# A change to a kernel

A Trainium2 kernel in raw Bass. Each change is traced through the code before it is run; then its result is given, and at the end why.

## The inputs

From the reference program:

~~~python
D_MODEL = 1024
BATCH = 1
SEQ = 256
DEPTH = 2
CHUNK = 64
Q_BLOCK = 128
N_MIXERS = 2
EPS = 1e-6
A_HEADS = 8
A_LAT = 128
IDX_HEADS = 8
IDX_DIM = 64
TOPK_MAX = 256
A_Q_COLS = A_HEADS * A_LAT
A_IN_COLS = A_Q_COLS + A_LAT + IDX_HEADS * IDX_DIM + IDX_DIM + IDX_HEADS
B_HEADS = D_MODEL // 256
B_DK = D_MODEL // B_HEADS
B_DV = 2 * B_DK
B_IN_COLS = 2 * D_MODEL + 2 * (B_HEADS * B_DV)
ROPE_BASE = 10000.0
D_FF = 2816
CONV_W = 3
N_A = (DEPTH + N_MIXERS - 1) // N_MIXERS
N_B = DEPTH // N_MIXERS
DEPTH_2 = 1
D_INNER = 2 * D_MODEL
SSD_HEAD_DIM = 64
SSD_HEADS = D_INNER // SSD_HEAD_DIM
SSD_GROUPS = 4
SSD_HEADS_PER_GROUP = SSD_HEADS // SSD_GROUPS
SSD_STATE = 128
CONV_WIDTH = 4
CHUNK_2 = 128
XBC_WIDTH = D_INNER + 2 * SSD_GROUPS * SSD_STATE
DT_MIN = 0.001
DT_MAX = 0.1
POOL_WINDOWS = (2, 4, 8, 16)
POOL_GROUPS = len(POOL_WINDOWS)
POOL_WIDTH = D_MODEL
POOL_GROUP_WIDTH = POOL_WIDTH // POOL_GROUPS
N_BRANCHES = 2
D_FF_2 = 4 * D_MODEL
N_MOD = 6
NORM_EPS = 1e-5
def setup_inputs(seed=0):
    out = dict(first_inputs(seed))
    for name, value in second_inputs(seed + 1).items():
        if name != "x":
            out[name + "_2"] = value
    return out
def setup_inputs(seed=0):
    import zlib
    import numpy as np
    out = dict(_drawn_inputs(seed))
    spreads = {}
    factors = {'a_q_g': 8.0,
     'a_k_g': 7.49,
     'b_out_g': 5.631,
     'f_conv_b': 4.674,
     'b_ada_2': 3.62,
     'norm_mix_w_2': 2.911,
     'conv_b_2': 36.677,
     'd_skip_2': 156.948,
     'ssd_norm_w_2': 5.224,
     'norm_mlp_w_2': 3.694}
    for name, (base, spread) in spreads.items():
        noise = np.random.default_rng([zlib.crc32(name.encode()), seed]).standard_normal(out[name].shape)
        drawn = base * np.exp(spread * noise) if base else spread * noise
        out[name] = __import__('jax').numpy.asarray(drawn.astype(out[name].dtype))
    for name, factor in factors.items():
        out[name] = (out[name] * factor).astype(out[name].dtype)
    return out
~~~

## The kernel

This version passes the check below. Parts that the changes do not touch are left out, as marked.

~~~python
from contextlib import ExitStack
import numpy as np
import concourse.bass as bass
from concourse import mybir
F32 = mybir.dt.float32
F32R = mybir.dt.float32r
BF16 = mybir.dt.bfloat16
ALU = mybir.AluOpType
ACT = mybir.ActivationFunctionType
AX = mybir.AxisListType
P = 128
SEQ, DM = 256, 1024
NT = DM // P
NB = SEQ // P
FF_PAIRS = 2816 // P
MLP_TILES = 4 * DM // P
HEADS_A, LAT, IDX_DIM, TOPK = 8, 128, 64, 64
HEADS_B = 4
GROUPS, GROUP_HEADS, SSD_HEADS, SSD_P = 4, 8, 32, 64
EPS_A, EPS_B = 1e-6, 1e-5
# ... lines 21 to 27 stand in the diff
S_AOUT = S_AIN + 14
S_FFN0 = S_AOUT + NT
S_B = S_FFN0 + 3 * FF_PAIRS
S_BOUT = S_B + 12 * HEADS_B
S_FFN1 = S_BOUT + 2 * NT
# ... lines 33 to 51 left out
_widths = [("ident", P), ("ones", P), ("halves", 2), ("dup", P), ("cos", SEQ), ("sin", SEQ), ("decay", HEADS_B * SEEN),
           ("admit", SEEN), ("tri", SEEN), ("ramp", 4 * 16)]
# ... lines 54 to 57 left out
def val(base, it=None, step=0):
# ... lines 59 to 61 left out
        self.eng, self.sem, self.n, self.it, self.per = eng, sem, 0, None, 0
# ... lines 63 to 67 left out
        self.it, self.per, self.start = it, per, self.n
    def leave(self, turns):
        assert self.n - self.start == self.per, (self.n - self.start, self.per)
        self.n, self.it, self.per = self.start + self.per * turns, None, 0
def build(nc, x, stream, ada, c_rows, params, consts, out):
    ctx = ExitStack()
    with ctx:
        def sb(name, shape, dt=F32):
            return ctx.enter_context(nc.sbuf_tensor(name, shape, dt))
        def sem(name):
            return ctx.enter_context(nc.semaphore(name))
        w_raw = sb("w_raw", [P, RING, SLAB])
        w_hi = sb("w_hi", [P, RING, SLAB], F32R)
# ... lines 81 to 93 stand in the diff
        inv_tok = sb("inv_tok", [P, NB])
        par, con = sb("par", [P, PARAMS]), sb("con", [P, CONSTS])
        rs_var, rs_root, rs_t = (sb(f"rs_{n}", [P, 24]) for n in ("var", "root", "t"))
        table_probe = sb("table_probe", [P, 7])
        diag = sb("diag", [P, 4, P])
        row_y, row_t = (diag[:, 2 * i:2 * i + 2].rearrange("p b t -> p (b t)") for i in range(2))
        eps_col = sb("eps_col", [P, 2])
        eps_cols = {EPS_A: eps_col[:, 0:1], EPS_B: eps_col[:, 1:2]}
        mod = sb("mod", [P, 48])
        eff_scale = sb("eff_scale", [P, 2, NT])
        arena = sb("arena", [P, ARENA])
        ps = ctx.enter_context(nc.psum_tensor("ps", [P, 8, 512], F32))
        top = [0]
        def area(*shape):
            n = int(np.prod(shape))
            piece = arena[:, top[0]:top[0] + n]
            top[0] += n
            assert top[0] <= ARENA, top[0]
            names = " ".join(f"d{i}" for i in range(len(shape)))
            if len(shape) == 1:
                return piece
            return piece.rearrange(f"p ({names}) -> p {names}", **{f"d{i}": s for i, s in enumerate(shape)})
# ... lines 116 to 121 left out
        w_landed = [sem(f"w_landed{i}") for i in range(RING)]
        w_hi_ready, w_lo_ready = sem("w_hi_ready"), sem("w_lo_ready")
        w_used = sem("w_used")
# ... lines 125 to 144 left out
        def split_hi(act, s, it=None, ds=0):
            act.wait_ge(w_landed[s % RING], val(16 * (s // RING + 1), it, 16 * ds // RING))
            if s >= RING:
                act.wait_ge(w_used, val(s - RING + 1, it, ds))
            act.activation(w_hi[:, s % RING], w_raw[:, s % RING], ACT.Copy).then_inc(w_hi_ready, 1)
        def split_lo(dve, s, it=None, ds=0):
            dve.wait_ge(w_hi_ready, val(s + 1, it, ds))
            dve.tensor_tensor(w_lo[:, s % RING], w_raw[:, s % RING], w_hi[:, s % RING].bitcast(F32),
                              ALU.subtract).then_inc(w_lo_ready, 1)
        def slab_ready(pe, s, it=None, ds=0):
            pe.wait_ge(w_lo_ready, val(s + 1, it, ds))
        def mm3(pe, o, wh, wl, xh, xl, start, stop, shared=False):
            pe.matmul(o, wh, xh, start=start, stop=False, skip_group_check=shared)
            pe.matmul(o, wh, xl, start=False, stop=False, skip_group_check=shared)
            return pe.matmul(o, wl, xh, start=False, stop=stop, skip_group_check=shared)
        def slab_gemm(pe, s, o, hi, lo, it=None, ds=0, first=True, last=True, each=None):
            slab_ready(pe, s, it, ds)
            for k in range(NT):
                if each:
                    each(k)
                t = slice(k * P, (k + 1) * P)
                mm = mm3(pe, o, w_hi[:, s % RING, t], w_lo[:, s % RING, t], hi[:, k], lo[:, k],
                         first and k == 0, last and k == NT - 1)
            mm.then_inc(w_used, 1)
        def two_slabs(pe, s, outs, hi, lo, each):
            slab_ready(pe, s + 1)
            for k in range(NT):
                each(k)
                t = slice(k * P, (k + 1) * P)
                for i, o in enumerate(outs):
                    n = (s + i) % RING
                    mm = mm3(pe, o, w_hi[:, n, t], w_lo[:, n, t], hi[:, k], lo[:, k], k == 0, k == NT - 1)
                    if k == NT - 1:
                        mm.then_inc(w_used, 1)
        def both_slab(pe, s, bank, both, it=None, ds=0, first=True, last=True):
# ... lines 180 to 184 left out
            mm.then_inc(w_used, 1)
        def down_slab(pe, s, hi, lo, first, last, it=None, ds=0, tiles=range(NT)):
# ... lines 187 to 194 left out
            if m == NT - 1:
                mm.then_inc(w_used, 1)
# ... lines 197 to 211 left out
        def add_squares(dve, i, j, n, base):
            dve.wait_ge(sq_added, base)
            dve.tensor_tensor(sq[:, i:i + n].rearrange("p m t -> p (m t)"), sq[:, i:i + n].rearrange("p m t -> p (m t)"),
                              sq[:, j:j + n].rearrange("p m t -> p (m t)"), ALU.add).then_inc(sq_added, 1)
# ... lines 216 to 226 left out
        def add_four(dve, n, per, it):
            for i, width in enumerate((2, 1)):
                dve.wait_ge(sq_added, val(n + i, it, per))
                dve.tensor_tensor(sq[:, 0:width].rearrange("p m t -> p (m t)"), sq[:, 0:width].rearrange("p m t -> p (m t)"),
                                  sq[:, width:2 * width].rearrange("p m t -> p (m t)"), ALU.add).then_inc(sq_added, 1)
        def ready(s, base):
            def wait_on(pe):
                def each(k):
                    pe.wait_ge(s, base + k + 1)
# ... lines 236 to 255 left out
        def row_root(act, r, sums, at, bank, n, eps, it=None):
            act.wait_ge(sums, at)
            act.activation(row_y, ps[:, bank, 0:SEQ], ACT.Abs_reciprocal_sqrt, bias=eps_cols[eps], scale=1.0 / n).then_inc(root_ready, 1)
        def row_inv(dve, step, r, bank, n, eps, o, done, it=None):
# ... lines 260 to 262 left out
            dve.scalar_tensor_tensor(out=o, in0=row_t, scalar=1.5, in1=row_y, op0=ALU.add, op1=ALU.mult).then_inc(done, 1)
        def load_root_table(act, v):
            act.activation(table_probe[:, v:v + 1], ones[:, 0:1], ACT.Abs_reciprocal_sqrt).then_inc(act_step, 1)
        def act_inv(act, v):
            act_root(act, RS[v], NB)
            act.wait_ge(spread_ready, 1)
            act.activation(inv[:, :], ps[:, sum_bank(v), SEQ:2 * SEQ], ACT.Copy).then_inc(inv_ready, 1)
# ... lines 270 to 273 left out
        def vec_inv(dve, step, v, eps):
            dve.wait_ge(sum_ready, v + 1)
            dve.tensor_scalar(rs_var[:, 0:NB], token_sums(sum_bank(v)), 1.0 / DM, eps, ALU.mult, ALU.add).then_inc(var_ready, 1)
# ... lines 277 to 279 left out
        def act_prep_pair(act, v, j, g):
            for m in (2 * j, 2 * j + 1):
                if g:
                    act.wait_ge(res_ready, NT * v + m + 1)
                    act.activation(a_hi[:, m], res[:, m], ACT.Copy, scale=pcol(g, m)).then_inc(a_hi_ready, 1)
            act.wait_ge(res_ready, NT * v + 2 * j + 2)
            act.activation(sq[:, 2 * j:2 * j + 2], res[:, 2 * j:2 * j + 2], ACT.Square).then_inc(sq_ready, 2)
        def act_prep(act, v, m, g):
            act.wait_ge(res_ready, NT * v + m + 1)
            act.activation(a_hi[:, m], res[:, m], ACT.Copy, scale=pcol(g, m)).then_inc(a_hi_ready, 1)
            square(act, v, m)
        def square(act, v, m):
            act.wait_ge(res_ready, NT * v + m + 1)
            act.activation(sq[:, m], res[:, m], ACT.Square).then_inc(sq_ready, 1)
        def vec_prep(dve, v, m, g):
            dve.wait_ge(a_hi_ready, NT * v + m + 1)
            dve.scalar_tensor_tensor(out=a_lo[:, m], in0=res[:, m], scalar=pcol(g, m), in1=a_hi[:, m].bitcast(F32),
                                     op0=ALU.mult, op1=ALU.subtract).then_inc(a_ready, 1)
        def hi_ahead(act, s, it=None, ds=0):
            if s < SLABS:
                split_hi(act, s, it, ds)
        def lo_ahead(dve, s, it=None, ds=0):
            if s < SLABS:
                split_lo(dve, s, it, ds)
        def out_pe(pe, s0, two, hi, lo, taken, base, each=(None, None)):
# ... lines 305 to 319 left out
        def out_vec(dve, s0, per, v, g, first_dot):
            for m in range(NT):
# ... lines 322 to 324 left out
                dve.wait_ge(w_used, s0 + per * (m + 1))
                dve.tensor_tensor(res[:, m], res[:, m], ps[:, 4 + (m + 2) % 4, 0:SEQ], ALU.add).then_inc(res_ready, 1)
# ... lines 327 to 337 left out
        top[0] = ada_base
# ... lines 339 to 348 left out
        def dot(dve, i, o, it=None, loads=0):
            dve.wait_ge(ada_landed[DOT_BUF[i]], val(16 * DOT_LOAD[i], it, 16 * loads))
            dve.tensor_tensor_reduce(ada_raw[:, DOT_BUF[i]], ada_raw[:, DOT_BUF[i]], cond_row, 1.0, 0.0,
                                     ALU.mult, ALU.add, o).then_inc(dot_done, 1)
        top[0] = 0
        x_tok = area(NB, DM)
        top[0] = 0
# ... lines 356 to 360 left out
        rel = area(2, 512)
        w_idx = area(NB, HEADS_A)
        score, work, pick = area(SEEN), area(SEEN), area(SEEN)
        best = area(NB, 8)
# ... lines 365 to 371 stand in the diff
        best_ready, replaced = sem("best_ready"), sem("replaced")
        a_out_f = sem("a_out_f")
        eps_ready = sem("eps_ready")
        idle_ready, x_in_2, par_in_2, ones_in, admit_in = (sem(n) for n in ("idle_ready", "x_in_2", "par_in_2", "ones_in", "admit_in"))
# ... lines 376 to 391 left out
        def attention_pe(pe):
# ... lines 393 to 487 left out
            def logits(h):
# ... lines 489 to 491 left out
                pe.matmul(ps[:, 4 + h % 2, P:SEEN], q_f[:, h, P:SEQ], k_n[:, :], start=True, stop=True).then_inc(logit_ready, 1)
# ... lines 493 to 499 left out
            def weigh(h):
# ... lines 501 to 506 left out
                pe.matmul(o[:, P:SEQ], c_tok[:, 1], prob_t[:, h % 2, SEQ:SEEN], start=False, stop=True).then_inc(o_ready, 1)
# ... lines 508 to 803 left out
        top[0] = 0
        up, conv = area(2, 2, SEQ), area(2, 2, SEQ)
        gate, glu = area(2, SEQ), area(2, SEQ)
        f = {n: sem(f"ffn_{n}") for n in ("up_out", "tap", "conv", "gate", "glu", "hi", "operand")}
# ... lines 808 to 900 left out
        def ffn_vec(dve, step, L, s0, v, next_gain):
# ... lines 902 to 904 left out
            def evict(p, half, s, it, ds):
                dve.wait_ge(w_used, val(s + half + 1, it, ds))
                dve.tensor_tensor(up[:, p % 2, half], ps[:, 6 - 2 * (p % 2) + half, 0:SEQ], inv[:, :], ALU.mult).then_inc(f["up_out"], 1)
            def taps(p, half, it):
                dve.wait_ge(f["tap"], val(2 * FF_PAIRS * L + 2 * p + half + 1, it, 2 * UNROLL))
# ... lines 910 to 913 left out
                dve.scalar_tensor_tensor(out=t[:, 2:SEQ], in0=u[:, 0:SEQ - 2], scalar=prm(p, 3 * half, it),
                                         in1=t[:, 2:SEQ], op0=ALU.mult, op1=ALU.add).then_inc(f["conv"], 1)
# ... lines 916 to 919 left out
            def low(p, it=None):
                dve.wait_ge(f["hi"], val(FF_PAIRS * L + p + 1, it, UNROLL))
                dve.tensor_tensor(b_lo[:, p % 4], glu[:, p % 2], b_hi[:, p % 4].bitcast(F32), ALU.subtract).then_inc(f["operand"], 1)
# ... lines 923 to 975 left out
            if L == 1:
                dve.tensor_tensor(mod[:, :], mod[:, :], pcol("b_ada", n=ADA_TILES), ALU.add).then_inc(mod_ready, 1)
# ... lines 978 to 985 left out
        def down_sum(dve, end, j, used):
            if j < 3:
                dve.wait_ge(down_done, 3 * end + j + 1)
            else:
                dve.wait_ge(w_used, used)
        def add_down(dve, used, v, g, end):
            for j in range(NT // 2):
                down_sum(dve, end, j, used)
                dve.tensor_tensor(res[:, 2 * j:2 * j + 2].rearrange("p m t -> p (m t)"), res[:, 2 * j:2 * j + 2].rearrange("p m t -> p (m t)"),
                                  ps[:, j, :], ALU.add).then_inc(res_ready, 2)
# ... lines 996 to 1004 left out
        DOT_AT = (2, 4, 5, 6, 8, 9)
        assert len(DOT_AT) == HEAD_DOTS
        top[0] = 0
        cos_i, sin_i = area(SEQ), area(SEQ)
# ... lines 1009 to 1015 stand in the diff
        assert top[0] <= ada_base
        g_taken, ret_taken = sem("g_taken"), sem("ret_taken")
        rot_ready, qk_ready, decayed_ready, v_ready = (sem(n) for n in ("rot_ready", "qk_ready", "decayed_ready", "v_ready"))
        ret_ready, ret_sq, ret_sum, ret_inv = (sem(n) for n in ("ret_ready", "ret_sq", "ret_sum", "ret_inv"))
        g_silu, y_ready, y_hi, y_operand = sem("g_silu"), sem("y_ready"), sem("y_hi"), sem("y_operand")
        def retention_pe(pe):
            def v_slab(s, i, it):
                slab_ready(pe, s, it, HEAD)
                for kk in range(2):
                    k = 2 * i + kk
                    w = slice(kk * 512, (kk + 1) * 512)
                    for b in range(NB):
                        t = slice(b * P, (b + 1) * P)
                        mm = mm3(pe, ps[:, 4 + b, :], a_hi[:, k, t], a_lo[:, k, t], w_hi[:, s % RING, w], w_lo[:, s % RING, w],
                                 k == 0, k == NT - 1)
                mm.then_inc(w_used, 1)
# ... lines 1032 to 1038 left out
            def weigh(h, it):
                pe.wait_ge(decayed_ready, per_head(1, 1, h, it))
                pe.wait_ge(v_ready, per_head(2, 2, h, it))
                for e in range(4):
# ... lines 1043 to 1046 left out
                    pe.matmul(o[:, P:SEQ], v_tok[:, 1, c], decayed[:, SEQ:SEEN], start=False, stop=True).then_inc(ret_ready, 1)
            def sums(h, it):
                pe.wait_ge(sq_added, per_head(ADDED_RET + 2, 2, h, it))
                pe.matmul(ps[:, 7, 0:SEQ], ones, sq[:, 0], start=True, stop=True).then_inc(ret_sum, 1)
# ... lines 1051 to 1076 left out
            def tile_of(n):
                def each(k):
                    pe.wait_ge(y_operand, n + k + 1)
                return each
            out_pe(pe, S_BOUT, True, b_hi, b_lo, res_ready, 3 * NT, (tile_of(0), tile_of(NT)))
        def retention_act(act):
            def head(h, it=None):
# ... lines 1084 to 1086 left out
                for j in range(12):
# ... lines 1088 to 1091 left out
                    if j == 7:
                        act.wait_ge(w_used, val(s + 1, it, HEAD))
                        for b in range(NB):
                            act.activation(v_tok[:, b], ps[:, 4 + b, :], ACT.Copy, scale=inv_tok[:, b:b + 1]).then_inc(v_ready, 1)
                    if j == 9:
                        for i in range(2):
                            act.wait_ge(ret_ready, per_head(2 * i + 2, 4, h, it))
                            act.activation(sq[:, 2 * i:2 * i + 2].rearrange("p m t -> p (m t)"), ps[:, 4 + i, :], ACT.Square).then_inc(ret_sq, 1)
# ... lines 1100 to 1103 left out
                for e in range(4):
                    act.wait_ge(y_ready, per_head(e + 1, 4, h, it))
                    o = slice(e, e + 1) if it is None else bass.ds(it * 4 + 4 * h + e, 1)
                    act.activation(b_hi[:, o].rearrange("p a t -> p (a t)"), y_b[:, e], ACT.Copy).then_inc(y_hi, 1)
# ... lines 1108 to 1111 left out
        def retention_vec(dve, step):
            add_pairs(dve, 2)
            def tables():
# ... lines 1115 to 1118 left out
                dve.tensor_tensor(cos_i, const("cos", SEQ), inv[:, :], ALU.mult).then_inc(g_taken, 1)
                dve.tensor_tensor(sin_i, const("sin", SEQ), inv[:, :], ALU.mult).then_inc(ret_taken, 1)
                dve.wait_ge(ret_taken, 1)
            def head(h, it=None):
                def rotary(o, bank, used):
                    dve.wait_ge(w_used, val(used, it, HEAD))
# ... lines 1125 to 1128 left out
                    dve.tensor_tensor(o[:, 1], turn_t[:, 2], turn_t[:, 3], ALU.add).then_inc(rot_ready, 1)
                for j in range(12):
# ... lines 1131 to 1152 left out
                    if j >= 8:
                        dve.wait_ge(w_used, val(s + 1, it, HEAD))
                        dve.tensor_tensor(g_b[:, j - 8], ps[:, j - 8, 0:SEQ], inv[:, :], ALU.mult).then_inc(g_taken, 1)
                dve.wait_ge(ret_inv, per_head(1, 1, h, it))
                def y_lo(e):
                    dve.wait_ge(y_hi, per_head(e + 1, 4, h, it))
                    o = slice(e, e + 1) if it is None else bass.ds(it * 4 + 4 * h + e, 1)
                    dve.tensor_tensor(b_lo[:, o].rearrange("p a t -> p (a t)"), y_b[:, e],
                                      b_hi[:, o].bitcast(F32).rearrange("p a t -> p (a t)"), ALU.subtract).then_inc(y_operand, 1)
                d = FFN_DOTS + HEAD_DOTS * h
                dve.wait_ge(dot_done, val(d + HEAD_DOTS, it, HEAD_DOTS))
                step(dve.tensor_copy(mod[:, d:d + HEAD_DOTS] if it is None else mod[:, bass.ds(it * HEAD_DOTS + d, HEAD_DOTS)], head_dots[:, 0:HEAD_DOTS]))
# ... lines 1165 to 1179 left out
            step.leave(HEADS_B - 1)
            out_vec(dve, S_BOUT, 2, 3, "ffn_g1", FFN_DOTS + HEAD_DOTS * HEADS_B)
        top[0] = 0
        gained = area(NT, SEQ)
# ... lines 1184 to 1190 stand in the diff
            def gain(m):
                act.wait_ge(res_ready, NT * 4 + m + 1)
                act.activation(gained[:, m], res[:, m], ACT.Copy, scale=eff_scale[:, 0, m:m + 1]).then_inc(gained_ready, 1)
            act.wait_ge(mod_ready, 2)
# ... lines 1195 to 1199 left out
            for m in range(NT):
                act.wait_ge(scaled_ready, m + 1)
                act.activation(a_hi[:, m], gained[:, m], ACT.Identity, bias=mix_shift(m)).then_inc(a_hi_ready, 1)
        def mod_vec(dve, step):
            dve.wait_ge(mod_ready, 1)
            for n, (gain_col, col) in MOD.items():
                ins = dve.scalar_tensor_tensor(out=eff_scale[:, n - 4], in0=mod[:, col + NT:col + 2 * NT], scalar=1.0, in1=pcol(gain_col, n=NT),
                                               op0=ALU.add, op1=ALU.mult)
# ... lines 1208 to 1210 left out
            def scale(m):
                dve.wait_ge(gained_ready, m + 1)
                dve.tensor_tensor(gained[:, m], gained[:, m], inv[:, :], ALU.mult).then_inc(scaled_ready, 1)
            def low(m):
                dve.wait_ge(a_hi_ready, NT * 4 + m + 1)
                dve.scalar_tensor_tensor(out=a_lo[:, m], in0=gained[:, m], scalar=mix_shift(m), in1=a_hi[:, m].bitcast(F32),
                                         op0=ALU.add, op1=ALU.subtract).then_inc(a_ready, 1)
# ... lines 1218 to 1221 left out
                    scale(m + 2)
                low(m)
        GRP = 12
        top[0] = 0
# ... lines 1226 to 1232 stand in the diff
        y_f = y_seen[:, 0:4 * SEQ].rearrange("p (a t) -> p a t", a=4)
        seen = [y_seen[:, c:c + SEEN] for c in (4 * SEQ, 4 * SEQ + SEEN, 0, SEEN)]
        cum_rows = nc.dram_tensor("cum_rows", (GROUPS, GROUP_HEADS * SEQ), F32, kind="Internal").ap()
        cum_all = c_hi.bitcast(F32)
        cb = area(SEEN)
# ... lines 1238 to 1241 left out
        top[0] = tail + 2 * 512
# ... lines 1243 to 1245 left out
        top[0] = tail
        gates = area(2 * NT, SEQ)
        top[0] = 0
# ... lines 1249 to 1271 left out
        def ssd_pe(pe):
# ... lines 1273 to 1298 left out
            def tail_sums(g, it):
                pe.wait_ge(sq_added, in_group(ADDED_SSD + 2, 2, g, it))
                pe.matmul(ps[:, 5, 0:SEQ], ones, sq[:, 0], start=True, stop=True).then_inc(ysum_ready, 1)
            def group(g, it=None):
# ... lines 1303 to 1355 left out
                def inside(work, at):
                    def each(k):
                        if k == at:
                            work()
# ... lines 1360 to 1385 left out
            def pools():
                for a in range(2):
# ... lines 1388 to 1396 left out
                    mm.then_inc(w_used, 1)
            for m in range(2 * NT):
# ... lines 1399 to 1406 left out
                slab_gemm(pe, gate_at(m), ps[:, m % 4, 0:SEQ], a_hi, a_lo)
# ... lines 1408 to 1411 left out
            def merge_tile(m, it=None):
# ... lines 1413 to 1415 left out
                if m < NT - 1:
# ... lines 1417 to 1419 left out
                    both_slab(pe, s + 2, bank + 1, c_both[:, :, :, 0:SEQ], it, 6)
                else:
                    slab_gemm(pe, s, ps[:, bank, 0:SEQ], b_hi, b_lo, last=False)
                    slab_gemm(pe, s + 1, ps[:, bank, 0:SEQ], b_hi[:, NT:2 * NT], b_lo[:, NT:2 * NT], first=False)
                    slab_gemm(pe, s + 2, ps[:, bank + 1, 0:SEQ], c_hi, c_lo)
            with pe.Fori(0, NT // 2 - 1) as it:
                for m in range(2):
                    merge_tile(m, it)
            for m in range(NT - 2, NT):
                merge_tile(m)
# ... lines 1430 to 1436 stand in the diff
            def tail(j, g, it):
                if j == 1:
                    act.wait_ge(yz_ready, in_group(1, 1, g, it))
                    act.activation(sq[:, 0:4], z_s, ACT.Square).then_inc(ysq_ready, 1)
                if j == 3:
                    row_root(act, RS_SSD + g, ysum_ready, in_group(1, 1, g, it), 5, 512, EPS_B, it)
                if j == 6:
                    act.wait_ge(yn_ready, in_group(1, 1, g, it))
                    o = slice(4 * g, 4 * g + 4) if it is None else bass.ds(it * 4 + 4 * g, 4)
                    act.activation(b_hi[:, o], y_f, ACT.Copy).then_inc(yhi_ready, 1)
            def group(g, it=None):
# ... lines 1448 to 1450 left out
                def used(j):
                    act.wait_ge(w_used, val(S_GRP + GRP * g + j + 1, it, GRP))
# ... lines 1453 to 1455 left out
                def gaps(k):
                    for b in range(NB):
                        c = slice(0, SEQ) if b == 0 else slice(SEQ, SEEN)
                        h = GROUP_HEADS * g + k
                        h = slice(h, h + 1) if it is None else bass.ds(it * GROUP_HEADS + h, 1)
# ... lines 1461 to 1481 left out
                for j in range(GRP):
# ... lines 1483 to 1502 left out
                    elif j < 10:
                        act.activation(z_s[:, j - 6], ps[:, j % 4, 0:SEQ], ACT.Copy).then_inc(z_done, 1)
                    else:
                        o = u_f[:, 2 * g + j - 10] if it is None else u_f[:, bass.ds(it * 2 + 2 * g + j - 10, 1)].rearrange("p a t -> p (a t)")
                        act.activation(o, ps[:, j % 4, 0:SEQ], ACT.Copy).then_inc(u_done, 1)
# ... lines 1508 to 1512 left out
            def pools():
                for a in range(2):
                    hi_ahead(act, S_POOL + a + 4)
                    act.wait_ge(w_used, S_POOL + a + 1)
# ... lines 1517 to 1520 left out
                    act.activation(c_hi[:, 4 * a:4 * a + 4], sq[:, 4 * a:4 * a + 4], ACT.Copy).then_inc(pw_hi, 1)
            for m in range(2 * NT):
# ... lines 1523 to 1526 left out
                act.wait_ge(w_used, gate_at(m) + 1)
# ... lines 1528 to 1530 left out
                if m - 1 in POOL_AT:
                    g = POOL_AT.index(m - 1)
                    act.wait_ge(pooled_ready, g + 1)
                    act.activation(c_hi[:, 2 * g:2 * g + 2], win_of(g), ACT.Copy).then_inc(pooled_hi, 1)
            def merge_tile(m, it=None):
                for n in range(3):
                    split_hi(act, S_MERGE + 3 * m + n + 4, it, 6)
                if m < NT - 1:
                    act.wait_ge(w_used, val(S_MERGE + 3 * m + 3, it, 6))
                    for n in range(2):
                        ins = act.activation(low_part[:, m % 2, n], ps[:, 2 * (m % 2) + n, SEQ:2 * SEQ], ACT.Copy)
                    ins.then_inc(low_parts, 1)
                act.wait_ge(merged_ready, val(m + 1, it, 2))
                o = a_hi[:, m] if it is None else a_hi[:, bass.ds(it * 2 + m, 1)].rearrange("p a t -> p (a t)")
                act.activation(o, merged[:, m % 2], ACT.Copy).then_inc(merged_hi, 1)
# ... lines 1546 to 1551 left out
            for m in range(NT):
                hi_ahead(act, S_WOUT + m + 4)
                act.wait_ge(res_ready, NT * 5 + m + 1)
                act.activation(c_hi[:, m], res[:, m], ACT.Copy, scale=eff_scale[:, 1, m:m + 1]).then_inc(a_hi_ready, 1)
# ... lines 1556 to 1558 left out
        def ssd_vec(dve, step):
            mod_vec(dve, step)
            lo_ahead(dve, S_DT + 2)
            h = slice(0, SSD_HEADS)
            dve.wait_ge(w_used, S_DT + 1)
            dve.tensor_scalar(dt_x[h], ps[h, 4, 0:SEQ], pcol("dt_bias", 0, SSD_HEADS), None, ALU.add).then_inc(dt_x_ready, 1)
# ... lines 1565 to 1571 stand in the diff
                step(dve.tensor_copy(dt_s, ps[:, 5, 0:2 * SSD_HEADS]))
                dve.scalar_tensor_tensor(out=dt_e, in0=dt_s, scalar=-1.0, in1=dt_s, op0=ALU.mult, op1=ALU.max).then_inc(dt_x_ready, 1)
            def softplus():
                dt = dt_tok.rearrange("p b h -> p (b h)")
                dve.wait_ge(dt_e_ready, 1)
                step(dve.tensor_scalar(dt_z, dt_e, 2.0, None, ALU.add))
# ... lines 1578 to 1581 left out
                for n in range(13, 1, -2):
                    step(dve.scalar_tensor_tensor(out=dt, in0=dt, scalar=1.0 / n, in1=dt_e, op0=ALU.add, op1=ALU.mult))
                step(dve.scalar_tensor_tensor(out=dt, in0=dt, scalar=1.0, in1=dt_z, op0=ALU.add, op1=ALU.mult))
                step(dve.tensor_scalar(dt, dt, 2.0, None, ALU.mult))
                dve.scalar_tensor_tensor(out=dt, in0=dt_s, scalar=0.0, in1=dt, op0=ALU.max, op1=ALU.add).then_inc(dt_x_ready, 1)
# ... lines 1587 to 1593 left out
            def skip(t, g, it):
                dve.wait_ge(y_done, in_group(4 * (t // 2) + 4, 8, g, it))
                step(dve.scalar_tensor_tensor(out=cv[:, 2 + t], in0=cv[:, 2 + t], scalar=prm(30 + t, g, it),
                                              in1=ps[:, 4 if t // 2 else 7, (t % 2) * SEQ:(t % 2 + 1) * SEQ], op0=ALU.mult, op1=ALU.add))
            def tail(j, g, it):
# ... lines 1599 to 1614 left out
                if j == 7:
                    dve.wait_ge(yhi_ready, in_group(1, 1, g, it))
                    o = slice(4 * g, 4 * g + 4) if it is None else bass.ds(it * 4 + 4 * g, 4)
                    dve.tensor_tensor(b_lo[:, o], y_f, b_hi[:, o].bitcast(F32), ALU.subtract).then_inc(yssd_ready, 1)
            def group(g, it=None):
                def heads_of(c, n=1):
                    return slice(c, c + n) if it is None else bass.ds(it * GROUP_HEADS + GROUP_HEADS * g + c, n)
                def gaps(k):
# ... lines 1623 to 1628 left out
                    for b in range(NB):
                        c = slice(0, SEQ) if b == 0 else slice(SEQ, SEEN)
                        dve.tensor_scalar(seen[k % 4][:, c], cum_all[:, k, b * P:SEQ], cum_tok[:, b, heads_of(k)], 0.0,
                                          ALU.subtract, ALU.min).then_inc(gap_ready, 1)
# ... lines 1633 to 1636 left out
                for j in range(GRP):
# ... lines 1638 to 1661 left out
                    if j == 7:
                        dve.wait_ge(cb_masked, in_group(1, 1, g, it))
                        for b in range(NB):
                            dve.wait_ge(x_turned, in_group(b + 1, 2, g, it))
                            dve.tensor_tensor(x_tok2[:, b].rearrange("p (h d) -> p h d", h=GROUP_HEADS),
                                              ps[:, 5 + b, :].rearrange("p (h d) -> p h d", h=GROUP_HEADS),
                                              dt_tok[:, b, heads_of(0, GROUP_HEADS)].unsqueeze(2).broadcast_to((P, GROUP_HEADS, SSD_P)), ALU.mult).then_inc(x_tok_ready, 1)
# ... lines 1669 to 1692 left out
            def pool(g):
# ... lines 1694 to 1712 left out
                dve.scalar_tensor_tensor(out=cur, in0=cur, scalar=0.5 ** (g + 1), in1=u, op0=ALU.mult, op1=ALU.subtract).then_inc(pooled_ready, 1)
                dve.wait_ge(pooled_ready, g + 1)
            def pooled_lo(g):
                dve.wait_ge(pooled_hi, g + 1)
                dve.tensor_tensor(c_lo[:, 2 * g:2 * g + 2], win_of(g), c_hi[:, 2 * g:2 * g + 2].bitcast(F32), ALU.subtract).then_inc(pooled_operand, 1)
                dve.wait_ge(pooled_operand, g + 1)
            def pools():
                for a in range(2):
                    lo_ahead(dve, S_POOL + a + 3)
                    dve.wait_ge(pw_hi, a + 1)
                    dve.tensor_tensor(c_lo[:, 4 * a:4 * a + 4], sq[:, 4 * a:4 * a + 4], c_hi[:, 4 * a:4 * a + 4].bitcast(F32),
                                      ALU.subtract).then_inc(pw_operand, 4)
# ... lines 1725 to 1736 left out
            def merge_tile(m, it=None):
# ... lines 1738 to 1749 left out
                else:
                    dve.wait_ge(w_used, S_MERGE + 3 * m + 3)
# ... lines 1752 to 1755 left out
                dve.tensor_tensor(merged[:, u], part[:, u, 0], part[:, u, 1], ALU.add).then_inc(merged_ready, 1)
                dve.wait_ge(merged_hi, val(m + 1, it, 2))
                lo, hi = (x[:, m] if it is None else x[:, bass.ds(it * 2 + m, 1)].rearrange("p a t -> p (a t)") for x in (a_lo, a_hi.bitcast(F32)))
                dve.tensor_tensor(lo, merged[:, u], hi, ALU.subtract).then_inc(merged_operand, 1)
# ... lines 1760 to 1766 left out
            def lower(m):
                dve.wait_ge(a_hi_ready, NT * 5 + m + 1)
                dve.scalar_tensor_tensor(out=c_lo[:, m], in0=res[:, m], scalar=eff_scale[:, 1, m:m + 1], in1=c_hi[:, m].bitcast(F32),
                                         op0=ALU.mult, op1=ALU.subtract).then_inc(a_ready, 1)
            for m in range(NT):
                dve.wait_ge(w_used, S_WOUT + m + 1)
                dve.scalar_tensor_tensor(out=res[:, m], in0=ps[:, 4 + (m + 2) % 4, 0:SEQ], scalar=mod[:, 2 * NT + m:2 * NT + m + 1], in1=res[:, m],
                                         op0=ALU.mult, op1=ALU.add).then_inc(res_ready, 1)
# ... lines 1775 to 1781 left out
        top[0] = 0
        up_m, relu, hidden = area(3, SEQ), area(3, SEQ), area(3, SEQ)
        up_shift = area(4)
# ... lines 1785 to 1788 left out
        up_out, relu_ready, hidden_ready, hidden_hi, hidden_operand = (
            sem(n) for n in ("up_out", "relu_ready", "hidden_ready", "hidden_hi", "hidden_operand"))
# ... lines 1791 to 1794 left out
        def up_at(n):
            return S_MLP + (n if n < 2 else 2 * n - 2)
        def down_at(n):
            return S_MLP + (2 * n + 3 if n < MLP_TILES - 2 else MLP_TILES + n)
        def tile_of(n):
# ... lines 1800 to 1811 stand in the diff
                if b == NB - 1:
                    mm.then_inc(w_used, 1)
            def down(n, it=None):
                pe.wait_ge(hidden_operand, val(n + 1, it, 3))
                slab_ready(pe, down_at(n), it, 6)
                for b in range(NB):
                    down_block(n, b, it)
            def turn_res(r):
                b, half = r // 2, r % 2
                for m in range(4):
                    mm = pe.transpose(ps[:, r, m * P:(m + 1) * P], res[:, 4 * half + m, b * P:(b + 1) * P], ident)
                mm.then_inc(turned, 1)
            pe.wait_ge(shift_ready, 1)
            pe.wait_ge(res_ready, 6 * NT - 1)
            up_tile(0, each=ready(a_ready, 5 * NT)(pe))
# ... lines 1827 to 1845 left out
            for n in range(MLP_TILES - 4, MLP_TILES):
                pe.wait_ge(hidden_operand, n + 1)
                slab_ready(pe, down_at(n))
# ... lines 1849 to 1851 left out
        def mlp_act(act):
            def relu_of(n, it=None):
                act.wait_ge(up_out, val(n + 1, it, 3))
                if n >= 3:
                    act.wait_ge(hidden_ready, val(n - 2, it, 3))
                act.activation(relu[:, n % 3], up_m[:, n % 3], ACT.Relu, bias=up_shift[:, n % 3:n % 3 + 1]).then_inc(relu_ready, 1)
            def high(n, it=None):
# ... lines 1859 to 1865 stand in the diff
            def tile(n, it=None):
                hi_ahead(act, up_at(n) + 4, it, 6)
                if n == 0:
                    norm_root(act, 5, EPS_B)
                    for r in range(4):
# ... lines 1871 to 1882 left out
            def end_square(b, half):
                act.wait_ge(summed, 2 * b + half + 1)
                act.activation(sq[:, 4 * b + 2 * half:4 * b + 2 * half + 2].rearrange("p m t -> p (m t)"), res_tok[:, b, 512 * half:512 * half + 512],
                               ACT.Square, accum_out=sq_sum[:, b, half:half + 1]).then_inc(end_sq, 1)
            for b in range(NB):
# ... lines 1888 to 1892 left out
                act.activation(result[:, b, 0:512], result[:, b, 0:512], ACT.Copy, scale=inv_end[:, b:b + 1]).then_inc(half_0_ready, 1)
        def mlp_vec(dve, step):
            def evict(n, it=None):
                dve.wait_ge(w_used, val(up_at(n) + (n < MLP_TILES - 1), it, 6))
# ... lines 1897 to 1903 stand in the diff
                    dve.wait_ge(hidden_operand, val(n - 2, it, 3))
# ... lines 1905 to 1911 stand in the diff
                    norm_inv(dve, step, 5, EPS_B)
                    dve.wait_ge(inv_ready, 5)
                evict(n, it)
                if n >= 2:
# ... lines 1916 to 1927 left out
            def end_sum(b, half):
                w = slice(512 * half, 512 * half + 512)
                if (b, half) == (NB - 1, 1):
                    dve.wait_ge(w_used, SLABS)
                else:
                    dve.wait_ge(down_done, 3 * 3 + 2 * b + half + 1)
                step(dve.tensor_tensor(result[:, b, w], ps[:, 2 * b + half, :], gate_row[:, w], ALU.mult))
                dve.tensor_tensor(res_tok[:, b, w], res_tok[:, b, w], result[:, b, w], ALU.add).then_inc(summed, 1)
            def end_var(b):
                dve.wait_ge(end_sq, 2 * b + 2)
                step(dve.tensor_tensor(rs_t[:, 0:1], sq_sum[:, b, 0:1], sq_sum[:, b, 1:2], ALU.add))
                dve.tensor_scalar(rs_var[:, 0:1], rs_t[:, 0:1], 1.0 / DM, EPS_B, ALU.mult, ALU.add).then_inc(var_ready, 1)
# ... lines 1940 to 1952 left out
        def _(sp):
# ... lines 1954 to 1962 left out
            def load(s, it=None, ds=0):
                slot = s % RING
                if s >= RING:
                    sp.wait_ge(w_lo_ready, val(s - RING + 1, it, ds))
# ... lines 1967 to 1983 left out
            sp.dma_start(const("admit", SEEN), consts[:, CC["admit"]:CC["tri"]]).then_inc(admit_in, 16)
# ... lines 1985 to 1988 left out
            for h in range(HEADS_A):
                slot = (S_AOUT + h) % RING
                sp.wait_ge(w_lo_ready, S_AOUT + h - RING + 1)
# ... lines 1992 to 2020 left out
        def _(pool):
# ... lines 2022 to 2025 left out
            for g in range(GROUPS):
# ... lines 2027 to 2029 left out
                pool.dma_start(cum_all, cum_rows[g:g + 1].rearrange("a (h t) -> a h t", t=SEQ).broadcast_to((P, GROUP_HEADS, SEQ))).then_inc(rows_landed, 16)
            pool.wait_ge(mod_ready, 1)
            pool.dma_start(row_cols[0].rearrange("(m p) -> p m", p=P), mod[:, 5 * NT:6 * NT], allow_slow_non_contiguous=True).then_inc(rows_stored, 16)
# ... lines 2033 to 2035 left out
            pool.dma_start(gate_row, row_cols[0:1].broadcast_to((P, DM))).then_inc(rows_landed, 16)
            pool.dma_start(final_row, row_cols[1:2].broadcast_to((P, DM))).then_inc(rows_landed, 16)
# ... lines 2038 to 2132 left out
def _consts():
# ... lines 2134 to 2141 left out
    inv = (np.float32(1.0) / np.float32(10000.0) ** (np.arange(0, 256, 2, dtype=np.float32) / np.float32(256))).astype(np.float32)
# ... lines 2143 to 2174 left out
~~~

## The check

Each version is built for the chip and then run in the instruction-level simulator with its race detector on. The run must end, and the outputs must be finite and agree with the reference within bounds. A version can fail by a data race, a semaphore race, a deadlock, NaN or inf, wrong values, a read of memory that it has not written, or a refusal by the build. The simulator fills memory that was never written with NaN and refuses most reads of bytes that still belong to an earlier tile.

## Change 1, to the kernel above

~~~diff
--- before.py
+++ after.py
@@ -21,7 +21,7 @@
 MASKED, TAKEN = -3.0e38, -3.3e38
 SEEN = 384
 LINE = 8
-ARENA = 9180
+ARENA = 8936
 RING = 6
 SLAB = 8 * P
 S_AIN = 0
@@ -81,13 +81,13 @@
         w_lo = sb("w_lo", [P, RING, SLAB], F32R)
         sb("between", [P, LINE])
         a_hi, a_lo = sb("a_hi", [P, NT, SEQ], F32R), sb("a_lo", [P, NT, SEQ], F32R)
+        h_hi, h_lo = (a.rearrange("p m t -> p (m t)")[:, 2 * LINE:2 * LINE + 6 * SEQ].rearrange("p (m t) -> p m t", m=6) for a in (a_hi[:, :], a_lo[:, :]))
         b_both = sb("b_both", [P, 2 * NT, 2, SEQ], F32R)
         b_hi, b_lo = b_both[:, :, 0], b_both[:, :, 1]
         n_both, n_hi, n_lo = b_both[:, NT:2 * NT], b_hi[:, NT:2 * NT], b_lo[:, NT:2 * NT]
-        c_lines = sb("c_both", [P, NT, 2 * SEQ + 4 * LINE], F32R)
-        c_both = c_lines[:, :, 0:2 * (SEQ + LINE)].rearrange("p m (i t) -> p m i t", i=2)
-        c_hi_wide, c_lo_wide = c_both[:, :, 0, 0:SEQ + 2], c_both[:, :, 1, 0:SEQ + 2]
-        c_hi, c_lo = c_hi_wide[:, :, 0:SEQ], c_lo_wide[:, :, 0:SEQ]
+        c_both = sb("c_both", [P, NT, 2, SEQ + 4 * LINE], F32R)
+        c_hi_wide = c_both[:, :, 0, 0:SEQ + 2]
+        c_hi, c_lo = c_both[:, :, 0, 0:SEQ], c_both[:, :, 1, 0:SEQ]
         res = sb("res", [P, NT, SEQ])
         sq = sb("sq", [P, NT, SEQ])
         inv = sb("inv", [P, SEQ])
@@ -365,7 +365,8 @@
         rows_at = top[0]
         key_squares = area(6, SEQ)
         top[0] = rows_at
-        logit, prob, prob_t = area(2, SEEN), area(2, SEEN), area(2, SEEN)
+        logit, prob = area(2, SEEN), area(2, SEEN)
+        prob_t = sq[:, 0:3].rearrange('p m t -> p (m t)').rearrange('p (h t) -> p h t', h=2)
         peak, low, mass, share = area(2, 2), area(2, 2), area(2, 2), area(2, 2)
         q_scale = area(NB, HEADS_A)
         q_part = [slice(0, P), slice(P, SEEN)]
@@ -1009,7 +1010,7 @@
         q_rot, k_rot = area(2, SEQ), area(2, SEQ)
         v_tok = area(NB, 512)
         g_b = area(4, SEQ)
-        decayed = area(SEEN)
+        decayed = sq[:, 4:6].rearrange('p m t -> p (m t)')[:, 0:SEEN]
         turn_t = area(4, SEQ)
         inv_r = k_rot[:, 0]
         y_n, y_b = q_rot, turn_t
@@ -1184,7 +1185,7 @@
         gained_ready, scaled_ready = sem("gained_ready"), sem("scaled_ready")
         MOD = {4: ("mix_w", 0), 5: ("mlp_w", 3 * NT)}
         shift_hi, shift_ready = sem("shift_hi"), sem("shift_ready")
-        mlp_shift = mod[:, MOD[5][1]:MOD[5][1] + NT].unsqueeze(2).broadcast_to((P, NT, 2))
+        mlp_shift = mod[:, MOD[5][1]:MOD[5][1] + NT].unsqueeze(2)
         def mix_shift(m):
             return mod[:, m:m + 1]
         def mod_act(act):
@@ -1226,7 +1227,7 @@
         u_f = area(NT, SEQ)
         cv = area(6, SEQ)
         z_s = area(4, SEQ)
-        inv_s = area(SEQ)
+        inv_s = inv[:, :]
         tail = top[0]
         x_tok2 = area(NB, 512)
         y_seen = area(4 * SEQ + 2 * SEEN)
@@ -1430,7 +1431,7 @@
             out_pe(pe, S_WOUT, False, a_hi, a_lo, res_ready, 5 * NT, (ready(merged_operand, 0)(pe),))
         def ssd_act(act):
             mod_act(act)
-            act.activation(c_hi_wide[:, :, SEQ:SEQ + 2], mlp_shift, ACT.Copy).then_inc(shift_hi, 1)
+            act.activation(c_hi_wide[:, :, SEQ:SEQ + 1], mlp_shift, ACT.Copy).then_inc(shift_hi, 1)
             hi_ahead(act, S_DT + 3)
             hi_ahead(act, S_DT + 4)
             act.activation(neg_a[0:SSD_HEADS, :], pcol("a_log", 0, SSD_HEADS), ACT.Exp).then_inc(decay_a, 1)
@@ -1565,7 +1566,7 @@
             dve.tensor_scalar(steps, const("tri", SEQ), -1.0, None, ALU.is_gt)
             dve.tensor_copy(head_row[0:SSD_HEADS], con[0:SSD_HEADS, CC["ident"]:CC["ident"] + 2].unsqueeze(2).broadcast_to((SSD_HEADS, 2, P)))
             dve.wait_ge(shift_hi, 1)
-            dve.tensor_tensor(c_lo_wide[:, :, SEQ:SEQ + 2], mlp_shift, c_hi_wide[:, :, SEQ:SEQ + 2].bitcast(F32), ALU.subtract).then_inc(shift_ready, 1)
+            dve.tensor_tensor(c_hi_wide[:, :, SEQ + 1:SEQ + 2], mlp_shift, c_hi_wide[:, :, SEQ:SEQ + 1].bitcast(F32), ALU.subtract).then_inc(shift_ready, 1)
             lo_ahead(dve, S_DT + 3)
             def steps_by_token():
                 dve.wait_ge(own_ready, 1)
@@ -1800,12 +1801,21 @@
             return 3 if n == MLP_TILES - 1 else n % 3
         def mlp_pe(pe):
             def up_tile(n, it=None, each=None):
-                slab_gemm(pe, up_at(n), ps[:, 4 + n % 3, 0:SEQ + 2], c_hi_wide, c_lo_wide, it, 6, each=each)
+                s, o = up_at(n), ps[:, 4 + n % 3, 0:SEQ + 2]
+                slab_ready(pe, s, it, 6)
+                for k in range(NT):
+                    if each:
+                        each(k)
+                    t = slice(k * P, (k + 1) * P)
+                    pe.matmul(o, w_hi[:, s % RING, t], c_hi_wide[:, k], start=k == 0, stop=False)
+                    pe.matmul(o[:, 0:SEQ], w_hi[:, s % RING, t], c_lo[:, k], start=False, stop=False)
+                    mm = pe.matmul(o, w_lo[:, s % RING, t], c_hi_wide[:, k], start=False, stop=k == NT - 1)
+                mm.then_inc(w_used, 1)
             def down_block(n, b, it=None):
                 s, t, o = down_at(n), slice(b * P, (b + 1) * P), tile_of(n)
                 for half in range(2):
                     w = slice(512 * half, 512 * half + 512)
-                    mm = mm3(pe, ps[:, 2 * b + half, :], b_hi[:, o, t], b_lo[:, o, t], w_hi[:, s % RING, w], w_lo[:, s % RING, w],
+                    mm = mm3(pe, ps[:, 2 * b + half, :], h_hi[:, o, t], h_lo[:, o, t], w_hi[:, s % RING, w], w_lo[:, s % RING, w],
                              n == 0, n == MLP_TILES - 1)
                     if n == MLP_TILES - 1 and (b, half) != (NB - 1, 1):
                         mm.then_inc(down_done, 1)
@@ -1859,7 +1869,7 @@
                 act.wait_ge(hidden_ready, val(n + 1, it, 3))
                 if 3 <= n < MLP_TILES - 1:
                     act.wait_ge(w_used, val(down_at(n - 3) + 1, it, 6))
-                act.activation(b_hi[:, tile_of(n)], hidden[:, n % 3], ACT.Copy).then_inc(hidden_hi, 1)
+                act.activation(h_hi[:, tile_of(n)], hidden[:, n % 3], ACT.Copy).then_inc(hidden_hi, 1)
             def res_copy(r):
                 act.wait_ge(turned, X_TURNS + r + 1)
                 act.activation(res_tok[:, r // 2, 512 * (r % 2):512 * (r % 2) + 512], ps[:, r, :], ACT.Copy).then_inc(res_tok_ready, 1)
@@ -1897,7 +1907,7 @@
                 if n >= 3:
                     dve.wait_ge(relu_ready, val(n - 2, it, 3))
                 dve.tensor_tensor(up_m[:, n % 3], ps[:, 4 + n % 3, 0:SEQ], inv[:, :], ALU.mult)
-                dve.tensor_copy(up_shift[:, n % 3:n % 3 + 1], ps[:, 4 + n % 3, SEQ:SEQ + 1]).then_inc(up_out, 1)
+                dve.tensor_reduce(up_shift[:, n % 3:n % 3 + 1], ps[:, 4 + n % 3, SEQ:SEQ + 2], AX.X, ALU.add).then_inc(up_out, 1)
             def hidden_of(n, it=None):
                 dve.wait_ge(relu_ready, val(n + 1, it, 3))
                 if n >= 3:
@@ -1905,7 +1915,7 @@
                 dve.tensor_tensor(hidden[:, n % 3], relu[:, n % 3], relu[:, n % 3], ALU.mult).then_inc(hidden_ready, 1)
             def low(n, it=None):
                 dve.wait_ge(hidden_hi, val(n + 1, it, 3))
-                dve.tensor_tensor(b_lo[:, tile_of(n)], hidden[:, n % 3], b_hi[:, tile_of(n)].bitcast(F32), ALU.subtract).then_inc(hidden_operand, 1)
+                dve.tensor_tensor(h_lo[:, tile_of(n)], hidden[:, n % 3], h_hi[:, tile_of(n)].bitcast(F32), ALU.subtract).then_inc(hidden_operand, 1)
             def tile(n, it=None):
                 lo_ahead(dve, up_at(n) + 3, it, 6)
                 if n == 0:
~~~

### Trace

1. Hunks in order.
 - `ARENA` goes 9180 → 8936.
 - `h_hi, h_lo`: new six-tile views of `a_hi`, `a_lo`, starting 16 elements in.
 - `c_both` becomes `[P, NT, 2, SEQ + 4*LINE]`; `c_lo_wide` and `c_lines` go.
 - `prob_t` moves to `sq[:, 0:3]`, and `decayed` to the first 384 of `sq[:, 4:6]`.
 - `mlp_shift` loses its broadcast.
 - `inv_s` becomes `inv`, so `tail` falls by 256.
 - The shift is stored as one high column (256) and one low column (257), both in the high half.
 - `up_tile` issues its own three matmuls into banks 4 to 6.
 - The MLP hidden operand moves from `b_hi/b_lo` to `h_hi/h_lo`.
 - `up_shift` comes from a `tensor_reduce` of two PSUM columns.

2. Space. `c_both` was 8·544·4 = 17408 bytes and is 8·576·4 = 18432: +1024. The arena goes 36720 → 35744: −976. Net is +48 bytes per partition. Known terms afterwards: weights 73728, `between` 32, `a` 16384, `b` 32768, `c` 18432, `res` and `sq` 16384, `inv` 1024, `con` 3266·4 = 13064, small buffers 8+288+28+2048+8+192+64 = 2636, arena 35744. They sum to 210196. The usable size by the Trainium skill's SBUF page is about 212992, leaving 2796 for `par`. `PARAMS` is set in omitted lines, so the total cannot be completed; a change of 48 bytes is the only movement.

3. Arena stages. SSD: `tail` = 2048+1536+1024 = 4608. `gates` then ends at 4608+4096 = 8704, below 8936. `x_tok2`, `y_seen`, `cb` end at 4608+1024+1792+384 = 7808, with omitted small pieces above. Any piece stacked above `inv_s` fell by 256 while the limit fell by 244. Retention: 512+1024+1024+1024+1024 = 4608, against 4992 before, under `assert top[0] <= ada_base`. Attention loses 768. Areas restarted at 0 in lines 1249 to 1271 are not visible, so their distance from the lower `tail` is not shown.

4. `c_both` layout. Row m has hi at 0..255, shift columns 256 and 257, lo at 288..543. `c_hi`, `c_lo` remain `[P, 8, 256]`. `merge_tile` passes `c_both[:, :, :, 0:SEQ]`, whose tile k is `[2, 256]` with step 288; still a legal moving operand of 512. `cum_all = c_hi.bitcast(F32)` covers columns 0..255 only, so the row DMAs leave the shift columns alone. Later `c_hi` writes (`pools`, `pooled`, `W_out`) are also within 0..255.

5. Who writes columns 256 and 257? `act.activation(c_hi_wide[:, :, SEQ:SEQ + 1], mlp_shift, ACT.Copy)` is `[P,8,1]` on both sides, after `act.wait_ge(mod_ready, 2)`. The Vector line waits `shift_hi` 1 and writes column 257 as shift minus its high part, in0 and in1 again `[P,8,1]`. It increments `shift_ready`, and `mlp_pe` has `pe.wait_ge(shift_ready, 1)` before `up_tile(0)`. Both columns are written before the first read.

6. `up_tile` by hand, n=0. Bank 4, columns 0:258. At k=0 the first matmul has `start=True` and overwrites all 258 columns, clearing the bank's bits as the Trainium skill's PSUM page describes. The second adds w_hi·c_lo to 0:256. The third adds w_lo times the wide operand to all 258. Columns 0..255 therefore get the same three products as `mm3`. Column 256 holds (w_hi+w_lo)·s_hi and column 257 (w_hi+w_lo)·s_lo; their sum is the full shift product. k=3 is the same without start; k=7 stops on the wide matmul. One `w_used` increment per slab remains, and `slab_ready(pe, s, it, 6)` remains.

7. Could accumulating into a sub-range of an open group be refused? `pe.matmul(o[:, P:SEQ], c_tok[:, 1], prob_t[...], start=False, stop=True)` adds without `skip_group_check`, but likely into exactly the range its own group opened. Here the first matmul opens the whole range, the second adds inside it, and the closing matmul covers the whole range.

8. The reduction. `tensor_reduce(up_shift[:, n%3:n%3+1], ps[:, 4+n%3, SEQ:SEQ+2], AX.X, ALU.add)` has one PSUM input, free-axis add, fp32 into SBUF. It keeps `.then_inc(up_out, 1)` in the place of the copy, and `evict` waits on `w_used` up_at(n)+1 first (more for the early tiles). The reuse wait on `relu_ready` n−2 stands above it.

9. Hidden operand in `a_hi/a_lo`. Does a reader of `a_hi` survive into the MLP? `out_pe(pe, S_WOUT, False, a_hi, a_lo, ...)` reads them last among the printed lines. `high(0)` waits `hidden_ready` 1, which follows `relu_ready`, `up_out`, and `w_used` of up slab 0. That slab is issued on TensorE after every W_out matmul, and the tensor-engine page says MATMULs complete in program order. The Vector reads of `a_hi` in `merge_tile` end with `merged_operand`, on which W_out waits. `low(0)` waits `hidden_hi`. Ordered on every schedule.

10. Slots. `tile_of` gives n%3, and 3 for n=31; six tiles exist. 16+6·256 = 1552 ≤ 2048. n=3 reuses slot 0 after `act.wait_ge(w_used, val(down_at(0) + 1, ...))`. The last tile takes the untouched slot 3. All three users, `high`, `low` and `down_block`, were renamed together.

11. `prob_t` in `sq`: 3·256 = 768 = 2·384, fp32 as before. Later writers: the squares of v=1 wait `res_ready` NT+m+1, which needs the output projection of the last head, issued after every `weigh` on TensorE. Earlier writers: the v=0 squares, and their sums feed the normalised inputs on which the logits rest. Whether attention also puts head squares in `sq` is in omitted lines; no printed line does.

12. `decayed` in `sq[:, 4:6]`: does the retention write there? `j == 9` squares go to `sq[:, 2*i:2*i+2]`, i=0,1, tiles 0..3; `add_four` touches 0..3; `sums` reads tile 0. Tiles 4 and 5 are free after `add_pairs(dve, 2)`, on which `inv` rests. The v=3 squares wait on `res_ready`, reached after the last `weigh` has completed.

13. `inv_s` on `inv`. Is the v=4 inverse needed after SSD starts? `scale(m)` multiplies `gained` by `inv` in `mod_vec`, the first thing in `ssd_vec`; `a_hi` is then already normalised, and the printed SSD evictions at j=6..11 are plain copies. `inv` is next written for v=5, whose sums depend on the `res` updates issued on Vector after all groups, and `mlp_vec` waits `inv_ready` 5 before `evict(0)`. The two lifetimes do not overlap.

14. Weighing. No printed line yields a fault. The riskiest new access is the write of `h_hi` over `a_hi`, closed by `act.wait_ge(hidden_ready, val(n + 1, it, 3))` through up slab 0's `w_used`. Residual doubt lies with omitted users of `sq` in attention, areas near the lower `tail`, and 48 bytes of space. The forecast is a pass.

Verdict before the run: it passes the check (chance of passing: 77 in 100).

### Result

The version passed the check. It also gave the right result on a Trainium2 chip.

## Why change 1 passed

A near version was refused by the build:

~~~text
AssertionError: ran out of SBUF while allocating tensor arena (dt.float32[128, 9180]); need 36720B, have 35744B (base=193600, top=229344)
  line 2181, in kernel: build(nc, out=out, **args)
  line 104, in build: arena = sb("arena", [P, ARENA])
  line 76, in sb: return ctx.enter_context(nc.sbuf_tensor(name, shape, dt))
~~~

From that version to this one:

~~~diff
--- before.py
+++ after.py
@@ -22,5 +22,5 @@
 SEEN = 384
 LINE = 8
-ARENA = 9180
+ARENA = 8936
 RING = 6
 SLAB = 8 * P
@@ -366,5 +366,6 @@
         key_squares = area(6, SEQ)
         top[0] = rows_at
-        logit, prob, prob_t = area(2, SEEN), area(2, SEEN), area(2, SEEN)
+        logit, prob = area(2, SEEN), area(2, SEEN)
+        prob_t = sq[:, 0:3].rearrange('p m t -> p (m t)').rearrange('p (h t) -> p h t', h=2)
         peak, low, mass, share = area(2, 2), area(2, 2), area(2, 2), area(2, 2)
         q_scale = area(NB, HEADS_A)
@@ -1010,5 +1011,5 @@
         v_tok = area(NB, 512)
         g_b = area(4, SEQ)
-        decayed = area(SEEN)
+        decayed = sq[:, 4:6].rearrange('p m t -> p (m t)')[:, 0:SEEN]
         turn_t = area(4, SEQ)
         inv_r = k_rot[:, 0]
@@ -1227,5 +1228,5 @@
         cv = area(6, SEQ)
         z_s = area(4, SEQ)
-        inv_s = area(SEQ)
+        inv_s = inv[:, :]
         tail = top[0]
         x_tok2 = area(NB, 512)
@@ -1907,5 +1908,5 @@
                     dve.wait_ge(relu_ready, val(n - 2, it, 3))
                 dve.tensor_tensor(up_m[:, n % 3], ps[:, 4 + n % 3, 0:SEQ], inv[:, :], ALU.mult)
-                dve.tensor_tensor(up_shift[:, n % 3:n % 3 + 1], ps[:, 4 + n % 3, SEQ:SEQ + 1], ps[:, 4 + n % 3, SEQ + 1:SEQ + 2], ALU.add).then_inc(up_out, 1)
+                dve.tensor_reduce(up_shift[:, n % 3:n % 3 + 1], ps[:, 4 + n % 3, SEQ:SEQ + 2], AX.X, ALU.add).then_inc(up_out, 1)
             def hidden_of(n, it=None):
                 dve.wait_ge(relu_ready, val(n + 1, it, 3))
~~~

The place nearest to breaking is SBUF space. The near version already had the wider `c_both` but kept `ARENA = 9180`, and the message says 36720 bytes were needed and 35744 were left (229344 − 193600). This version's `ARENA = 8936` asks for 8936·4 = 35744, so the arena fits with no byte spare. The rule that decides it is the allocator's limit in the message.

The smaller arena must still hold its stages. With `inv_s = area(SEQ)`, `gates` would end at 4864 + 4096 = 8960, 24 elements over, and `area` would assert. `inv_s = inv[:, :]` ends it at 8704. `inv` is free by then: `scale(m)` in `mod_vec` runs before the SSD groups, and `mlp_vec` waits `inv_ready` 5 before its evictions. Moving `prob_t` and `decayed` into `sq` shortens two other stages; whether both moves were required is not printed.

The near version also added two PSUM columns in one `tensor_tensor`. The Trainium skill's PSUM page says the second PSUM tensor of a VectorE instruction reads as zeros with no error. The build stopped first, so that was not run; `tensor_reduce` takes one PSUM input.

The trace in hindsight. Step 2 found the deciding net of +48 bytes but could not close the total, so space stayed a doubt; the message closes it at exactly zero spare. Step 3 showed `gates` ending at 8704 without noting that 8960 would have failed. Step 8 caught the single PSUM input, yet its "more for the early tiles" is false: `(n < MLP_TILES - 1)` adds 1 for n = 0..30 and 0 for n = 31. Steps 11, 12 and 13 rested partly on left-out attention lines, `add_pairs` and the users of `inv_s`; the pass settles those doubts. Step 14 named the `h_hi` write as riskiest, which its ordering does close, while the allocation had no margin.

To carry over. When a change widens one SBUF buffer and shrinks a shared arena to pay for it, add the net bytes, then re-add every stage's last offset against the new arena size and check the lifetime of each buffer moved out. Where a sum of PSUM columns is added on VectorE, count its PSUM tensor inputs.
